# A change to a kernel

A Trainium2 kernel in Tile for eight cores. Each change is traced through the code before it is run; then its result is given, and at the end why.

## The inputs

From the reference program:

~~~python
D_MODEL = 1024
BATCH = 1
SEQ = 512
DEPTH = 2
N_A_LAYERS = DEPTH // 2
N_B_LAYERS = DEPTH - N_A_LAYERS
DN_ALPHA = (2.0 * DEPTH) ** 0.25
DN_BETA = (8.0 * DEPTH) ** -0.25
LN_EPS = 1e-5
FFN_DIM = int(math.ceil(8 * D_MODEL / 3 / 256)) * 256
SGU_HIDDEN = 4 * D_MODEL
SGU_HALF = SGU_HIDDEN // 2
SGU_GROUPS = 8
SGU_GROUP_DIM = SGU_HALF // SGU_GROUPS
SGU_CHUNK = 128
N_HEADS = 16
N_KV_GROUPS = 4
HEADS_PER_GROUP = N_HEADS // N_KV_GROUPS
HEAD_DIM = D_MODEL // N_HEADS
CMP_LEN = 32
CMP_STRIDE = 16
PHI_HIDDEN = 256
SEL_LEN = 64
SEL_TOP_N = 8
N_LOCAL_BLOCKS = 2
WINDOW = 512
NSA_Q_BLOCK = 32
N_KV_SLOTS = 6
REL_BUCKETS = 32
REL_MAX_DIST = 128
NEG = -1e30
kernel_name = 'yoco_gmlp_nsa_macaron_deepnorm'
_drawn_inputs = setup_float32
def setup_float32(seed: int = 0) -> dict:
    key = jax.random.key(0)
    ks = jax.random.split(key, 24)
    f32 = jnp.float32
    def nrm(k, shape, scale):
        return jax.random.normal(k, shape, f32) * scale
    kv_scale = jnp.array([1.0, DN_BETA, 1.0, DN_BETA, 1.0, DN_BETA], f32)[None, :, None]
    kv_w = (nrm(ks[13], (D_MODEL, N_KV_SLOTS, N_KV_GROUPS * HEAD_DIM), D_MODEL ** -0.5) * kv_scale)
    return {
        'x': nrm(ks[0], (BATCH, SEQ, D_MODEL), 1.0),
        'rel_table': nrm(ks[1], (REL_BUCKETS, N_HEADS), 0.5),
        'ln_g': 1.0 + nrm(ks[2], (DEPTH, 3, D_MODEL), 0.05),
        'ln_b': nrm(ks[3], (DEPTH, 3, D_MODEL), 0.02),
        'ffn_w1': nrm(ks[4], (DEPTH, 2, D_MODEL, FFN_DIM), D_MODEL ** -0.5),
        'ffn_w3': nrm(ks[5], (DEPTH, 2, D_MODEL, FFN_DIM), D_MODEL ** -0.5),
        'ffn_w2': nrm(ks[6], (DEPTH, 2, FFN_DIM, D_MODEL), DN_BETA * FFN_DIM ** -0.5),
        'sgu_w_in': nrm(ks[7], (N_A_LAYERS, D_MODEL, SGU_HIDDEN), D_MODEL ** -0.5),
        'sgu_ln_g': 1.0 + nrm(ks[8], (N_A_LAYERS, SGU_HALF), 0.05),
        'sgu_ln_b': nrm(ks[9], (N_A_LAYERS, SGU_HALF), 0.02),
        'sgu_w_s': nrm(ks[10], (N_A_LAYERS, SGU_GROUPS, SGU_CHUNK, SGU_CHUNK), 0.05),
        'sgu_b_s': 1.0 + nrm(ks[11], (N_A_LAYERS, SGU_GROUPS, SGU_CHUNK), 0.05),
        'sgu_w_out': nrm(ks[12], (N_A_LAYERS, SGU_HALF, D_MODEL), DN_BETA * SGU_HALF ** -0.5),
        'kv_w': kv_w.reshape(D_MODEL, N_KV_SLOTS * N_KV_GROUPS * HEAD_DIM),
        'cmp_pe': nrm(ks[14], (2, CMP_LEN, HEAD_DIM), 0.5),
        'cmp_w1': nrm(ks[15], (2, CMP_LEN * HEAD_DIM, PHI_HIDDEN), (CMP_LEN * HEAD_DIM) ** -0.5),
        'cmp_b1': nrm(ks[16], (2, PHI_HIDDEN), 0.02),
        'cmp_w2': nrm(ks[17], (2, PHI_HIDDEN, HEAD_DIM), PHI_HIDDEN ** -0.5),
        'nsa_w_qg': nrm(ks[18], (N_B_LAYERS, D_MODEL, N_HEADS * HEAD_DIM + 3 * N_HEADS), D_MODEL ** -0.5),
        'nsa_w_o': nrm(ks[19], (N_B_LAYERS, N_HEADS * HEAD_DIM, D_MODEL), DN_BETA * (N_HEADS * HEAD_DIM) ** -0.5),
    }
def setup_float32(seed=0):
    import zlib
    import numpy as np
    out = dict(_drawn_inputs(seed))
    spreads = {}
    factors = {'rel_table': 4.711,
     'sgu_ln_g': 21.43,
     'sgu_ln_b': 51.509,
     'sgu_b_s': 5.0,
     'cmp_b1': 24.036}
    for name, (base, spread) in spreads.items():
        noise = np.random.default_rng([zlib.crc32(name.encode()), seed]).standard_normal(out[name].shape)
        drawn = base * np.exp(spread * noise) if base else spread * noise
        out[name] = jnp.asarray(drawn.astype(out[name].dtype))
    for name, factor in factors.items():
        out[name] = (out[name] * factor).astype(out[name].dtype)
    return out
def setup_inputs():
    return {k: jnp.asarray(v).astype(jnp.bfloat16) for k, v in setup_float32(0).items()}
~~~

## The kernel

This version passes the check below. Parts that the changes do not touch are left out, as marked.

~~~python
import math
from contextlib import ExitStack
import ml_dtypes
import numpy as np
import concourse.bass as bass
from concourse import mybir
BF = mybir.dt.bfloat16
F32 = mybir.dt.float32
I32 = mybir.dt.int32
ACT = mybir.ActivationFunctionType
OP = mybir.AluOpType
AX = mybir.AxisListType
GROUPS = [list(range(8))]
ALPHA = 4.0 ** 0.25
EPS = 1e-5
NEG = -1e30
C8 = ("core_a", "core_b", "hbm")
NT = 3
KT = [(0, 128), (128, 128), (256, 96)]
def input_shard_spec():
    return {
        "ffn_w1": (None, None, None, C8),
        "ffn_w3": (None, None, None, C8),
        "ffn_w2": (None, None, C8, None),
        "sgu_ln_g": (None, C8),
        "sgu_ln_b": (None, C8),
        "sgu_w_s": (None, C8, None, None),
        "sgu_b_s": (None, C8, None),
        "sgu_w_out": (None, C8, None),
        "nsa_w_o": (None, C8, None),
    }
def _buckets():
    n = np.arange(512)
    nf = np.maximum(n, 1).astype(np.float32)
    large = 16 + (np.log(nf / np.float32(16)) / np.float32(math.log(8.0)) * np.float32(16)).astype(np.int32)
    return np.where(n < 16, n, np.minimum(large, 31))
def _onehot():
    oh = np.zeros((33, 1024), np.float32)
    bk = _buckets()
    for e in range(1024):
        d = 511 - e
        oh[bk[d] if d >= 0 else 32, e] = 1.0
    return oh.astype(ml_dtypes.bfloat16)
LAT = {"PE": 0.15, "ACT": 0.15, "DVE": 0.13, "POOL": 0.15, "SP": 0.0, "NET": 0.2}
PE_NS = 1.0 / 1.95e3
WARM_T0 = 0.6
EV_DVE = 400
PE_SUM = {(0, 0), (0, 3), (2, 0), (3, 3), (4, 0), (5, 2), (5, 3)}
POOL_LN = {(0, 2), (0, 3), (1, 0), (2, 2), (3, 0), (3, 2), (3, 3), (4, 0), (4, 2), (5, 0), (5, 1), (5, 2), (5, 3)}
T1 = 4
T2 = 0
T3 = 2
ORD = 0
ORDERS = (
    "f0 k0 x0 f1 k1 x1 p0 f2 k2 x2 t1 f3 k3 x3 c0 t2 a0 a1 a2 a3",
    "f0 k0 x0 f1 k1 x1 p0 t1 k2 k3 c0 t2 f2 x2 f3 x3 a0 a1 a2 a3",
    "f0 k0 x0 f1 k1 x1 f2 k2 x2 p0 t1 k3 c0 t2 f3 x3 a0 a1 a2 a3",
)
TAILS = ("t0 l0 l1 l2 l3", "l0 t0 l1 l2 l3", "l0 l1 t0 l2 l3", "l0 l1 l2 t0 l3", "l0 l1 l2 l3")
PSB = 1
WARM_COLS = 5000
HOLD = 47.0
EV_SPLIT = 1
X1 = 3
RATE = 0.22
PRI = {
    "a1p": -237, "a3": 40, "a3p": -86, "bias": 126, "c0": -46, "f00": -19, "f00p": 22, "f01": 25, "f01p": -61, "f02": 24,
    "f02p": -254, "f03": 102, "f03p": 89, "f10": 30, "f10p": 10, "f11p": 170, "f12": 558, "f13p": 164, "f20": -65, "f20p": -28,
    "f21": -32, "f21p": -21, "f22p": -221, "f23": 2, "f23p": 115, "f30": 217, "f30p": -216, "f31": 966, "f31p": -96, "f32": -89,
    "f32p": -58, "f33": -95, "f33p": 17, "k0": 133, "k1": 64, "k2": -72, "k3": 249, "p0": 71, "pre": 56, "si0": 95,
    "si1": -119, "si2": -146, "si3": 210, "so0": 206, "so1": -682, "so1p": -267, "so2": -32, "so2p": 62, "so3": -39, "so3p": -242,
    "t0": 89, "t1": -26, "t3": 51, "tab": 6, "x00": -103, "x02n": -279, "x03": -88, "x03n": 89, "x10": -461, "x10n": 29,
    "x11": -81, "x11n": 135, "x12": 47, "x13": 100, "x13n": 25, "x20": 17, "x20n": 113, "x21": 140, "x21n": -129, "x22": 59,
    "x22n": 89, "x23n": -28, "x30n": -39, "x31": 2, "x31n": 224, "x32": -718, "x32n": 223, "x33": -320, "x33n": 196, "x40": 196,
    "x41": 116, "x41n": -81, "x42": 127, "x42n": 126, "x43": -532, "x43n": -130, "x50": 348, "x50n": -511, "x51": -118, "x51n": -33,
    "x52": 97, "x52n": -179, "x53": 260, "x53n": 107,
}
class Buf:
    def __init__(self, pool, shape, dt, tag, bufs, space):
        self.pool, self.shape, self.dt, self.tag, self.bufs, self.space = pool, shape, dt, tag, bufs, space
        self.tile = None
        self.slot = 0
        self.nops = 0
        self.acc = {}
        self.live = False
    def t(self):
        if self.tile is None:
            if self.tag is None:
                self.tile = self.pool.tile(self.shape, self.dt, name=f"b{id(self) % 9973}_{len(Buf.made)}")
            else:
                tg = f"{self.tag}_{self.slot}"
                self.tile = self.pool.tile(self.shape, self.dt, name=tg, tag=tg, bufs=1)
            Buf.made.append(self)
        return self.tile
    def __getitem__(self, idx):
        return self.t()[idx]
    made = []
class Op:
    __slots__ = ("eng", "dur", "fn", "deps", "succ", "prio", "bufs", "ndep", "ready", "start", "fin", "ins", "kind", "gate", "on", "key", "lab", "cols")
class Sched:
    def __init__(self):
        self.ops = []
        self.lab = ""
        Buf.made = []
    def op(self, eng, dur, fn, r=(), w=(), kind=None):
        o = Op()
        o.eng, o.dur, o.fn, o.kind = eng, dur, fn, kind
        o.prio = len(self.ops)
        o.lab = self.lab
        o.key = o.prio + PRI.get(self.lab, 0)
        o.deps, o.succ, o.bufs, o.ins, o.gate, o.on = set(), [], [], None, None, None
        for acc, wr in [(a, False) for a in r] + [(a, True) for a in w]:
            b, k = acc if isinstance(acc, tuple) else (acc, None)
            if b not in o.bufs:
                o.bufs.append(b)
            pe = eng == "PE"
            for kk, (lw, rd) in list(b.acc.items()):
                if k is None or kk is None or kk == k:
                    if lw is not None:
                        o.deps.add(lw)
                    if wr:
                        o.deps.update(rd)
                elif b.space == "PS":
                    if lw is not None and (lw.eng == "PE") != pe:
                        o.deps.add(lw)
                    if wr:
                        o.deps.update(d for d in rd if (d.eng == "PE") != pe)
        for acc, wr in [(a, False) for a in r] + [(a, True) for a in w]:
            b, k = acc if isinstance(acc, tuple) else (acc, None)
            if wr:
                if k is None:
                    b.acc = {None: (o, set())}
                else:
                    b.acc[k] = (o, set())
            else:
                lw, rd = b.acc.get(k, (None, set()))
                rd.add(o)
                b.acc[k] = (lw, rd)
        o.deps.discard(o)
        for b in o.bufs:
            b.nops += 1
        for d in o.deps:
            d.succ.append(o)
        self.ops.append(o)
        return o
    def run(self, fast_until=9.0):
        INF = 1e18
        engs = ["PE", "ACT", "DVE", "POOL", "SP"]
        free = dict.fromkeys(engs, 0.0)
        free["ACT"] = 0.1
        free["POOL"] = 1.1
        pend = {e: [] for e in engs}
        slots = {}
        dma_free = 0.0
        load_next = 0.0
        hs = 2.0
        remaining = {}
        for o in self.ops:
            o.ndep = len(o.deps)
            o.ready = 0.0
            for b in o.bufs:
                remaining[b] = b.nops
        order = []
        def push(o):
            for e in (["ACT", "DVE"] if o.eng == "EV" else [o.eng]):
                pend[e].append(o)
        for o in self.ops:
            if o.ndep == 0:
                push(o)
        bank = {}
        def avail(o, e):
            t = o.ready
            if e != "PE":
                for b in o.bufs:
                    if b.space == "PS":
                        for e2, f in bank.get(b, {}).items():
                            if e2 != e:
                                t = max(t, f + LAT[e2])
            for b in o.bufs:
                if b.tag is None or b.live:
                    continue
                fr = slots.setdefault((id(b.pool), b.tag), [(0.0, k) for k in range(b.bufs)])
                if not fr:
                    return INF
                t = max(t, min(fr)[0])
            return t
        n = len(self.ops)
        done = 0
        while done < n:
            best = None
            for e in engs:
                if not pend[e]:
                    continue
                if e == "SP":
                    o = min(pend[e], key=lambda o: o.prio)
                    a = avail(o, e)
                    c = (max(a, free[e], load_next, dma_free - 2.2, o.gate or 0.0), o.key, e, o)
                else:
                    av = [(avail(o, e), o) for o in pend[e]]
                    m = min(a for a, _ in av)
                    if m >= INF:
                        continue
                    t = max(free[e], m)
                    o = min((o for a, o in av if a <= t + 1e-9), key=lambda o: o.key + (EV_DVE if o.eng == "EV" and e == "DVE" else 0))
                    if o.eng == "EV":
                        oth = "DVE" if e == "ACT" else "ACT"
                        if max(free[oth], avail(o, oth)) < t - 1e-9:
                            continue
                    c = (t, o.key, e, o)
                if c[0] >= INF:
                    continue
                if best is None or c[:2] < best[:2]:
                    best = c
            if best is None:
                raise RuntimeError("scheduler stuck: " + str({e: len(p) for e, p in pend.items()}))
            t, _, e, o = best
            for p in pend.values():
                if o in p:
                    p.remove(o)
            o.start, o.on = t, e
            dur = o.dur[e] if isinstance(o.dur, dict) else o.dur
            for b in o.bufs:
                if b.tag is not None and not b.live:
                    fr = slots[(id(b.pool), b.tag)]
                    b.slot = min(fr)[1]
                    fr.remove(min(fr))
                    b.live = True
            if o.kind == "load" and e != "SP":
                d0 = max(dma_free, t + 1.05)
                dma_free = d0 + dur
                o.fin = dma_free + 0.9
                free[e] = t + 0.65
            elif o.kind == "load":
                d0 = max(dma_free, t + 1.05)
                dma_free = d0 + dur
                o.fin = dma_free + 0.9
                free[e] = t + 0.62
                load_next = t + (0.0 if t < fast_until else dur * 0.36 / RATE)
            elif o.kind == "net":
                trig = max(t, hs)
                d0 = max(dma_free, trig + 0.42)
                dma_free = d0 + dur
                o.fin = dma_free + 0.3
                free[e] = trig + 0.16
                hs = max(free[e] + 0.4, dma_free) + 0.27
            else:
                o.fin = t + dur
                free[e] = o.fin
                if e == "POOL":
                    hs = max(hs, o.fin + 0.67)
            lat = LAT[e]
            for b in o.bufs:
                if b.space == "PS" and e != "PE":
                    bank.setdefault(b, {})[e] = o.fin
            for b in o.bufs:
                remaining[b] -= 1
                if remaining[b] == 0 and b.tag is not None:
                    slots[(id(b.pool), b.tag)].append((o.fin + lat, b.slot))
            for s in o.succ:
                s.ndep -= 1
                s.ready = max(s.ready, o.fin + (0.0 if (s.eng == e and e == "PE") else lat))
                if s.ndep == 0:
                    push(s)
            order.append(o)
            done += 1
        order.sort(key=lambda o: (o.start, o.prio))
        return order
def kernel(tc, ins, outs):
    nc = tc.nc
    pid = nc.partition_id()
    with ExitStack() as es:
        W = es.enter_context(tc.sbuf_pool(name="weights", bufs=1))
        SB = es.enter_context(tc.sbuf_pool(name="work", bufs=2))
        PS = es.enter_context(tc.psum_pool(name="ps", bufs=2))
        K = Kern(tc, nc, ins, outs[0], pid, W, SB, PS)
        K.build()
        K.emit()
class Kern:
    def __init__(self, tc, nc, ins, out, pid, W, SB, PS):
        self.tc, self.nc, self.ins, self.out, self.pid = tc, nc, ins, out, pid
        self.W, self.SB, self.PS = W, SB, PS
        self.s = Sched()
        self.hold = 0.0
        self.V, self.S, self.T, self.G = nc.vector, nc.scalar, nc.tensor, nc.gpsimd
    def wb(self, shape, dt=BF, tag=None, bufs=1):
        return Buf(self.W, shape, dt, tag, bufs, "SB")
    def sb(self, tag, shape, dt=BF, bufs=2):
        return Buf(self.SB, shape, dt, tag, bufs, "SB")
    def ps(self, tag, shape=(128, 512), dt=F32):
        tag, n = ("ot", 2 - PSB) if tag == "ot" else ("m", 5 + PSB)
        return Buf(self.PS, list(shape), dt, tag, n, "PS")
    def load(self, buf, dst, src, nbytes, run=1024, key=None, eng="SP"):
        def fn(e):
            return (self.nc.sync if eng == "SP" else self.nc.scalar).dma_start(out=dst(), in_=src)
        eff = 1.0 if run >= 512 else 512.0 / run
        o = self.s.op(eng, nbytes * eff / 0.36e6, fn, w=[(buf, key)], kind="load")
        o.gate = self.hold
        return o
    def mm(self, steps, n, r, w, cols=None):
        def fn(e):
            i = None
            for (o, l, rh, st, sp) in steps:
                i = self.T.matmul(o(), l(), rh(), start=st, stop=sp)
            return i
        o = self.s.op("PE", len(steps) * max(n * PE_NS + 0.001, 0.026 if cols is None else 0.061), fn, r=r, w=w)
        o.cols = len(steps) * (n if cols is None else cols)
        return o
    def tr(self, steps, n, r, w, cols=None):
        def fn(e):
            i = None
            for (o, a, idt) in steps:
                i = self.T.transpose(o(), a(), idt())
            return i
        o = self.s.op("PE", len(steps) * max(n * PE_NS + 0.001, 0.026 if cols is None else 0.061), fn, r=r, w=w)
        o.cols = len(steps) * (n if cols is None else cols)
        return o
    def dve(self, n, fn, r, w, rate=1):
        return self.s.op("DVE", 0.07 + n / 960.0 / rate, lambda e: fn(self.V), r=r, w=w)
    def act(self, n, fn, r, w, psum=True):
        return self.s.op("ACT", (0.05 if psum else 0.095) + n / 1200.0, lambda e: fn(self.S), r=r, w=w)
    def evac(self, n, dst, src, r, w, scale=None, eng="EV"):
        def fn(e):
            if e == "ACT":
                if scale is None:
                    return self.S.copy(dst(), src())
                return self.S.activation(dst(), src(), ACT.Copy, scale=float(scale))
            if scale is None:
                return self.V.tensor_copy(dst(), src())
            return self.V.tensor_scalar(out=dst(), in0=src(), scalar1=float(scale), scalar2=None, op0=OP.mult)
        return self.s.op(eng, {"ACT": 0.05 + n / 1200.0, "DVE": 0.07 + n / 960.0}, fn, r=r, w=w)
    def flex(self, dur, fa, fv, r, w):
        return self.s.op("EV", dur, lambda e: fa(self.S) if e == "ACT" else fv(self.V), r=r, w=w)
    def net(self, dst, dst_ap, src, src_ap, nbytes, stream, **pat):
        def fn(e):
            d, a = dst_ap(), src_ap()
            with self.tc.collective(replica_groups=GROUPS, shared_outs=[d], sems=1, stream=stream) as cc:
                (sem,) = cc.sems
                inc = cc.remote_dma_broadcast_einops(d, a, remote_sem=sem, **pat)
                cc.wait_inc(sem, inc, acquire=[d])
        return self.s.op("POOL", nbytes * 8 / 0.36e6, fn, r=[src], w=[dst], kind="net")
    def emit(self):
        order = self.warm(self.s.run())
        tc = self.tc
        E = mybir.EngineType
        info = mybir.DependencyInfo(mybir.DependencyClass.Sync, mybir.DependencyReason.SCHED_ONLY)
        pes = []
        with tc.manual_schedule(engines={E.PE, E.DVE, E.Activation, E.Pool, E.SP}):
            for o in order:
                i = o.fn(o.on)
                o.ins = i
                if o.on == "PE":
                    if o.kind != "fill":
                        pes.append(o)
                elif o.kind == "load" and o.start > 9.0:
                    g = None
                    for p in reversed(pes):
                        if p.fin + 0.2 <= o.start:
                            g = p
                            break
                    if g is not None:
                        tc.add_manual_dep(i.ins, g.ins.ins.name, info, reason="pace loads")
    def warm(self, order):
        n = [0]
        def fn(e):
            n[0] += 1
            return self.T.matmul(
                self.fill[:, 0:128], self.zw[:, 0:128], self.zw[:, 0:128], start=n[0] == 1, stop=n[0] == 1,
                skip_group_check=n[0] > 1,
            )
        out, t, hist = [], WARM_T0, []
        step = 128 * PE_NS
        for o in order:
            if o.on == "PE":
                gap = o.start - t
                while hist and hist[0][0] < o.start - 3.4:
                    hist.pop(0)
                have = sum(c for _, c in hist)
                if gap > 0.12 and have < WARM_COLS:
                    for j in range(int(gap * 0.8 / step)):
                        f = Op()
                        f.on, f.eng, f.kind, f.fn, f.start, f.prio, f.fin = "PE", "PE", "fill", fn, t + j * step, -1, t + (j + 1) * step
                        out.append(f)
                        hist.append((f.start, 128))
                t = o.fin
                hist.append((o.start, o.cols))
        out += order
        out.sort(key=lambda o: (o.start, o.prio))
        return out
    def build(self):
        self.const()
        self.start()
        self.load_ffn(0)
        self.table(ACT.Silu if T1 else ACT.Gelu)
        self.load_small()
        self.load_sgu()
        self.load_cmp()
        self.load_ffn(1)
        N = range(4)
        self.hX, self.res, self.hL = [None] * 4, [None] * 4, [None] * 4
        def lab(n):
            self.s.lab = n
        for q in N:
            if q and q == T1:
                self.table(ACT.Gelu)
            if q == 0:
                lab("t0")
                self.xt(0)
                lab("tr")
                self.res_prep()
            if q == 0:
                for i in range(1, 4):
                    lab(f"t{i}")
                    self.spread(i, self.res[i])
            lab(f"f0{q}")
            a = self.ffn(0, q)
            lab("pre")
            if q == 0:
                self.vec_prep()
            if q == 1:
                self.sgu_prep()
            lab(f"x0{q}")
            self.exchange(q, a, 0)
        if T1 == 4:
            self.table(ACT.Gelu)
        lab("")
        A = [None] * 4
        for q in range(5):
            if q < 4:
                lab(f"si{q}")
                A[q] = self.sgu_in(q)
            if q == 0:
                lab("bias")
                self.bias_prep()
                self.hold = HOLD
                self.load_kv()
                self.load_ffn(2)
                self.load_cw()
                self.load_attn()
                self.load_ffn(3)
            if q > 0:
                lab(f"so{q - 1}")
                a = self.sgu_out(q - 1, *A[q - 1])
                lab(f"x1{q - 1}")
                self.exchange(q - 1, a, 1)
        for q in N:
            if q == T2:
                self.table(ACT.Silu)
            lab(f"f1{q}")
            a = self.ffn(1, q)
            lab(f"x2{q}")
            self.exchange(q, a, 2)
        for w in ORDERS[ORD].split() + TAILS[T3].split():
            k, q = w[:-1], int(w[-1])
            lab({"f": "f2", "x": "x3", "l": "f3"}.get(k, k) + str(q))
            if k == "f":
                A[q] = self.ffn(2, q)
            elif k == "k":
                self.kv(q)
            elif k == "x":
                self.exchange(q, A[q], 3)
            elif k == "p":
                self.cmp_prep()
            elif k == "c":
                self.compress()
            elif k == "t":
                self.table((ACT.Silu, ACT.Gelu, ACT.Exp)[q])
            elif k == "a":
                a = self.attn(q)
                lab(f"x4{q}")
                self.exchange(q, a, 4)
            else:
                a = self.ffn(3, q)
                lab(f"x5{q}")
                self.exchange(q, a, 5, gather=False)
                self.store(q)
    def const(self):
        nc = self.nc
        self.ident = self.wb([128, 128])
        self.zw, self.zwb = self.W.tile([128, 256], BF, name="zw"), Buf(None, None, None, None, 1, "X")
        self.onesm, self.ones1 = self.wb([128, 128]), self.wb([128, 128])
        self.s.op("DVE", 0.1, lambda e: self.V.memset(self.ones1[:], 1.0), w=[self.ones1])
        self.s.op(
            "POOL", 0.4,
            lambda e: self.G.affine_select(
                out=self.ident[:], in_=self.ones1[:], pattern=[[1, 128]], compare_op=OP.is_equal, fill=0.0, base=0,
                channel_multiplier=-1,
            ),
            r=[self.ones1], w=[self.ident],
        )
        self.aident = self.wb([128, 128])
        self.dve(
            128, lambda V: V.tensor_scalar(out=self.aident[:], in0=self.ident[:], scalar1=ALPHA, scalar2=None, op0=OP.mult),
            [self.ident], [self.aident],
        )
        self.fill = self.PS.tile([128, 256], F32, name="fill", tag="fill", bufs=1)
        self.s.op("DVE", 0.1, lambda e: self.V.memset(self.zw[:], 0.0), w=[self.zwb])
        self.s.op("DVE", 0.1, lambda e: self.V.memset(self.onesm[:], 1.0 / 1024), w=[self.onesm])
    def table(self, func):
        if not hasattr(self, "tab"):
            self.tab, self.gd = Buf(None, None, None, None, 1, "X"), self.wb([128, 1])
        self.func, self.s.lab = func, "tab"
        self.s.op("ACT", 1.4, lambda e: self.S.activation(self.gd[:], self.zw[:, 0:1], func), r=[self.zwb], w=[self.gd, self.tab])
    def start(self):
        x, pid = self.ins["x"], self.pid
        self.x = [self.sb("fin", [128, 8, 1024], BF, 1)]
        self.xo = self.wb([64, 1024])
        self.load(self.x[0], lambda: self.x[0][:, 0, :], x[0, 0:128, :], 262144, 2048)
    def load_x2(self):
        x, pid = self.ins["x"], self.pid
        for h in range(4):
            self.load(self.xo, lambda h=h: self.xo[16 * h:16 * h + 16, :], x[0, bass.ds(pid * 16 + 128 * h, 16), :], 32768, 2048, key=h)
    def load_ffn(self, n):
        l, k = divmod(n, 2)
        if n == 0:
            self.w13, self.w2 = [], []
        w = self.wb([128, 8, 704], BF, "w13", 3)
        w2 = self.wb([128, 3, 1024], BF, "w2", 3)
        self.w13.append(w)
        self.w2.append(w2)
        ng = 2 if n == 0 else 4
        for i, (h, m3, nm) in enumerate((h, m3, nm) for m3, nm in ((0, "ffn_w1"), (1, "ffn_w3")) for h in range(ng)):
            if n == 0 and i == X1:
                self.load_x2()
            if True:
                sl = slice(8 // ng * h, 8 // ng * (h + 1))
                self.load(
                    w, lambda w=w, sl=sl, m3=m3: w[:, sl, m3 * 352:m3 * 352 + 352],
                    self.ins[nm][l, k, sl.start * 128:sl.stop * 128, :].rearrange("(c p) f -> p c f", p=128),
                    90112 * 8 // ng, 704, key=(m3, h), eng="ACT" if n == 0 and h == 0 else "SP",
                )
        if n == 0 and X1 == 4:
            self.load_x2()
        for j, (o, m) in enumerate(KT):
            self.load(w2, lambda j=j, m=m: w2[0:m, j, :], self.ins["ffn_w2"][l, k, o:o + m, :], m * 2048, 2048, key=j)
    def load_small(self):
        ins, pid, nc = self.ins, self.pid, self.nc
        self.rows = self.wb([102, 128])
        R = self.rows
        self.load(R, lambda: R[0:48, :], ins["ln_g"][:, :, :].rearrange("a b (c p) -> (a b c) p", p=128), 12288, 256, key=0)
        self.load(R, lambda: R[48:96, :], ins["ln_b"][:, :, :].rearrange("a b (c p) -> (a b c) p", p=128), 12288, 256, key=1)
        self.load(R, lambda: R[96:98, :], ins["sgu_ln_g"][0, :].rearrange("(c p) -> c p", p=128), 512, 256, key=2)
        self.load(R, lambda: R[98:100, :], ins["sgu_ln_b"][0, :].rearrange("(c p) -> c p", p=128), 512, 256, key=3)
        self.load(
            R, lambda: R[100:102, :], ins["cmp_b1"][bass.ds(pid % 2, 1), :].rearrange("k (c p) -> (k c) p", p=128), 512, 256, key=4
        )
    def load_sgu(self):
        ins, pid, nc = self.ins, self.pid, self.nc
        self.wu, self.wv = self.wb([128, 8, 256]), self.wb([128, 8, 256])
        win = ins["sgu_w_in"]
        for w, off in ((self.wv, 2048), (self.wu, 0)):
            for h in range(4):
                self.load(
                    w, lambda w=w, h=h: w[:, 2 * h:2 * h + 2, :],
                    win[0, h * 256:(h + 1) * 256, bass.ds(pid * 256 + off, 256)].rearrange("(c p) f -> p c f", p=128),
                    131072, 512, key=h,
                )
        self.ws, self.bsrow = self.wb([128, 128]), self.wb([1, 128])
        self.load(self.ws, lambda: self.ws[:], ins["sgu_w_s"][0, 0, :, :], 32768, 256)
        self.load(self.bsrow, lambda: self.bsrow[:], ins["sgu_b_s"][0, :, :], 256, 256)
        self.wso = self.wb([128, 2, 1024])
        for j in range(2):
            self.load(self.wso, lambda j=j: self.wso[:, j, :], ins["sgu_w_out"][0, j * 128:(j + 1) * 128, :], 262144, 2048, key=j)
    def load_kv(self):
        ins, pid, nc = self.ins, self.pid, self.nc
        self.kvw = self.wb([128, 8, 5, 64])
        g64 = (pid // 2) * 64
        for j, o in enumerate([(pid % 2) * 256, 512, 1024, 768, 1280]):
            self.load(
                self.kvw, lambda j=j: self.kvw[:, :, j, :],
                ins["kv_w"][:, bass.ds(g64 + o, 64)].rearrange("(c p) f -> p c f", p=128), 131072, 128, key=j,
            )
    def load_cmp(self):
        ins, pid, nc = self.ins, self.pid, self.nc
        self.oneh, self.relc, self.valid = self.wb([33, 1024]), self.wb([33, 2]), self.wb([128, 1], F32)
        od = nc.inline_tensor(_onehot(), name="oneh_d")
        vd = nc.inline_tensor((np.arange(128) >= 31).astype(np.float32).reshape(128, 1), name="valid_d")
        self.load(self.oneh, lambda: self.oneh[:], od[:], 67584, 2048)
        self.load(self.valid, lambda: self.valid[:], vd[:], 8192, 512)
        self.s.op("DVE", 0.1, lambda e: self.V.memset(self.relc[32:33, :], NEG), w=[(self.relc, 1)])
        self.load(self.relc, lambda: self.relc[0:32, :], ins["rel_table"][:, bass.ds(pid * 2, 2)], 2048, 512, key=0)
    def load_cw(self):
        ins, pid, nc = self.ins, self.pid, self.nc
        self.cw1, self.cw2, self.perow = self.wb([128, 16, 256]), self.wb([128, 2, 64]), self.wb([16, 128])
        own = bass.ds(pid % 2, 1)
        for q in range(8):
            self.load(
                self.cw1, lambda q=q: self.cw1[:, 2 * q:2 * q + 2, :],
                ins["cmp_w1"][own, q * 256:(q + 1) * 256, :].rearrange("k (l p) f -> p (k l) f", p=128), 131072, 512, key=q,
            )
        self.load(self.cw2, lambda: self.cw2[:], ins["cmp_w2"][own, :, :].rearrange("k (j p) f -> p (k j) f", p=128), 32768, 128)
        self.load(
            self.perow, lambda: self.perow[:], ins["cmp_pe"][own, :, :].rearrange("k (l a) d -> (k l) (a d)", a=2), 4096, 256
        )
    def load_attn(self):
        ins, pid, nc = self.ins, self.pid, self.nc
        self.wqg, self.wo = self.wb([128, 8, 134]), self.wb([128, 1024])
        self.load(
            self.wqg, lambda: self.wqg[:, :, 0:128],
            ins["nsa_w_qg"][0, :, bass.ds(pid * 128, 128)].rearrange("(c p) f -> p c f", p=128), 262144, 256, key=0,
        )
        self.load(
            self.wqg, lambda: self.wqg[:, :, 128:134],
            ins["nsa_w_qg"][0, :, bass.ds(pid * 6 + 1024, 6)].rearrange("(c p) f -> p c f", p=128), 32768, 128, key=1,
        )
        self.load(self.wo, lambda: self.wo[:], ins["nsa_w_o"][0, :, :], 262144, 2048)
    def xt(self, q):
        hx = self.sb(f"h{q}", [128, 8, 128], BF, 1)
        self.hX[q] = hx
        px = self.ps("ff", (128, 8, 128), BF)
        self.tr(
            [
                (lambda c=c: px[:, c, :], lambda c=c: self.x[0][:, 0, c * 128:(c + 1) * 128], lambda: self.ident[:])
                for c in range(8)
            ],
            128, r=[self.x[0], self.ident], w=[px],
        )
        for g in range(2):
            self.evac(
                512, lambda g=g: hx[:].rearrange("p r (t c) -> p c (r t)", c=8)[:, 4 * g:4 * g + 4],
                lambda g=g: px[:, 4 * g:4 * g + 4, :], r=[px], w=[(hx, g)],
            )
    def res_prep(self):
        po = self.ps("o", (128, 8, 64), BF)
        self.tr(
            [
                (lambda c=c: po[:, c, :], lambda c=c: self.xo[:, c * 128:(c + 1) * 128], lambda: self.ident[0:64, 0:64])
                for c in range(8)
            ],
            64, r=[self.xo, self.ident], w=[po],
        )
        for q in range(4):
            y = self.sb(f"y{q}", [128, 16, 8], BF, 2)
            self.evac(128, lambda y=y: y[:].rearrange("p t c -> p c t"), lambda q=q: po[:, :, q * 16:(q + 1) * 16], r=[po], w=[y])
            self.res[q] = y
    def rhs(self, hx, c):
        return hx[:].rearrange("p r (t c) -> p (r t) c", c=8)[:, :, c]
    def vec_prep(self):
        self.vt, self.vtf, self.vg = self.wb([128, 102]), self.wb([128, 102], F32), self.wb([128, 102], F32)
        pv = self.ps("pt", (128, 102), BF)
        self.tr([(lambda: pv[:], lambda: self.rows[:], lambda: self.ident[0:102, 0:102])], 102, r=[self.rows, self.ident], w=[pv])
        self.dve(102, lambda V: V.tensor_copy(self.vt[:], pv[:]), r=[pv], w=[self.vt])
        self.dve(102, lambda V: V.tensor_copy(self.vtf[:], self.vt[:]), r=[self.vt], w=[self.vtf])
        self.dve(
            102, lambda V: V.tensor_scalar(out=self.vg[:], in0=self.vt[:], scalar1=0.375, scalar2=None, op0=OP.mult),
            r=[self.vt], w=[self.vg],
        )
    def exchange(self, q, snd, ln, gather=True):
        pe, pool = (ln, q) in PE_SUM, (ln, q) in POOL_LN
        r8 = self.sb(f"r8_{q}", [128, 8, 128], BF, 1)
        self.net(
            r8, lambda: r8[:], snd, lambda: snd[:].rearrange("p s c t -> p s (c t)"), 32768, f"s{q}",
            rearrange="R p S f -> S p R f",
        )
        zz, res = self.sb("zz", [128, 8, 2, 16], BF, 2), self.res[q]
        if pe:
            zp = self.ps("o")
            self.mm(
                [(lambda: zp[:, 0:128], lambda: self.aident[:], lambda: res[:].rearrange("p t c -> p c t"), True, False)],
                128, [res, self.aident], [zp],
            )
            self.mm(
                [(lambda: zp[:, 0:128], lambda: self.ident[:], lambda s=s: r8[:, s], False, s == 7) for s in range(8)],
                128, [r8, self.ident], [zp],
            )
            self.evac(
                128, lambda: zz[:, :, 0, :], lambda: zp[:, 0:128].rearrange("p (c t) -> p c t", t=16), [zp], [(zz, 0)],
            )
            self.act(
                128, lambda S: S.activation(zz[:, :, 1, :], zp[:, 0:128].rearrange("p (c t) -> p c t", t=16), ACT.Square),
                [zp], [(zz, 1)],
            )
        else:
            self.vsum(r8, zz, res)
        st = self.ps("pt")
        self.mm(
            [
                (lambda: st[:, 0:32], lambda: self.onesm[:], lambda c=c: zz[:, c].rearrange("p a t -> p (a t)"), c == 0, c == 7)
                for c in range(8)
            ],
            32, r=[zz, self.onesm], w=[st],
        )
        msq, var = self.sb("msq", [128, 16], F32, 2), self.sb("var", [128, 16], F32, 2)
        self.act(16, lambda S: S.activation(msq[:], st[:, 0:16], ACT.Square), [st], [msq])
        self.dve(
            16,
            lambda V: V.scalar_tensor_tensor(
                out=var[:], in0=st[:, 16:32], scalar=EPS, in1=msq[:], op0=OP.add, op1=OP.subtract
            ),
            [st, msq], [var],
        )
        mu = self.sb("mu", [128, 16], F32, 2)
        if pool:
            self.act(16, lambda S: S.copy(mu[:], st[:, 0:16]), [st], [mu])
        rstd = self.rsqrt(var, [128, 16])
        self.s.lab = f"x{ln}{q}n"
        zc, zg, zr = (self.sb(k, [128, 8, 16], F32, 2) for k in ("zc", "zg", "zr"))
        two = lambda fn, r, w: self.s.op("POOL", 0.39, lambda e: fn(self.G), r=r, w=w) if pool else self.dve(128, fn, r, w)
        two(
            lambda V: V.tensor_tensor(
                out=zc[:], in0=zz[:, :, 0, :], in1=(mu if pool else st)[:, 0:16].unsqueeze(1).to_broadcast([128, 8, 16]), op=OP.subtract
            ),
            [zz, mu if pool else st], [zc],
        )
        two(
            lambda V: V.tensor_tensor(
                out=zg[:], in0=zc[:], in1=self.vg[:, ln * 8:ln * 8 + 8].unsqueeze(2).to_broadcast([128, 8, 16]), op=OP.mult
            ),
            [zc, self.vg], [zg],
        )
        self.dve(
            128,
            lambda V: V.tensor_tensor(out=zr[:], in0=zg[:], in1=rstd[:].unsqueeze(1).to_broadcast([128, 8, 16]), op=OP.mult),
            [zg, rstd], [zr],
        )
        y = self.sb(f"y{q}", [128, 16, 8], BF, 2)
        self.dve(
            128,
            lambda V: V.tensor_tensor(
                out=y[:].rearrange("p t c -> p c t"), in0=zr[:], in1=self.vt[:, 48 + ln * 8:56 + ln * 8].unsqueeze(2).to_broadcast([128, 8, 16]), op=OP.add
            ),
            [zr, self.vt], [y],
        )
        self.res[q] = y
        if not gather:
            return
        self.spread(q, y)
    def spread(self, q, y):
        hn = self.sb(f"h{q}", [128, 8, 128], BF, 1)
        self.net(
            hn, lambda: hn[:], y, lambda: y[:].rearrange("p t c -> p (t c)"), 32768, f"s{q}", repeat="R p f -> S p R f"
        )
        self.hX[q] = hn
# ... lines 733 to 809 left out
    def ffn(self, n, q):
        silu = self.func == ACT.Silu
        hid, hx = self.sb("hid", [128, 3, 128], BF, 2), self.hX[q]
        w13, w2 = self.w13[n], self.w2[n]
        first = n == 0 and q == 0
        def glu(dst, key, m, pf, N, N0):
            sx = self.sb("sx", [128, 256], F32, 3)
            if silu:
# ... lines 818 to 828 left out
            self.dve(
                N, lambda V: V.tensor_tensor(out=dst(), in0=sx[0:m, 0:N], in1=pf[0:m, N0:N0 + N], op=OP.mult), [sx, pf], [key]
            )
        def body():
# ... lines 833 to 1075 left out
    def compress(self):
# ... lines 1077 to 1102 left out
        self.net(cr, lambda: cr[:], cs, lambda: cs[:], 8192, "c", repeat="R p f -> S p R f")
        g2 = (self.pid // 2) * 2
        vT = self.wb([64, 32])
        self.dve(
            32, lambda V: V.tensor_copy(self.kcT[:], cr[:, bass.ds(g2, 1), :].rearrange("p r f -> p (r f)")), [cr], [self.kcT]
        )
        self.dve(
            32, lambda V: V.tensor_copy(vT[:], cr[0:64, bass.ds(g2 + 1, 1), :].rearrange("p r f -> p (r f)")), [cr], [vT]
        )
        pt = self.ps("pt", (32, 64), BF)
        self.tr([(lambda: pt[:], lambda: vT[:], lambda: self.ident[0:64, 0:64])], 64, [vT, self.ident], [pt])
        self.dve(64, lambda V: V.tensor_copy(self.vz[0:31, 64:128], pt[0:31, :]), [pt], [self.vz])
    def bias_prep(self):
# ... lines 1116 to 1124 left out
        for a in range(2):
            dr = self.nc.dram_tensor(f"skew{a}", [128 * 1024], BF)
            drb = Buf(None, None, None, None, 1, "D")
            self.s.op(
                "SP", 0.8,
                lambda e, dr=dr, a=a: self.nc.sync.dma_start(
                    out=dr[:].rearrange("(a p f) -> a p f", a=1, f=1024), in_=ue[a:a + 1, :].unsqueeze(1).to_broadcast([1, 128, 1024])
# ... lines 1132 to 1134 left out
            self.s.op(
                "SP", 0.8,
                lambda e, dr=dr, a=a: self.nc.sync.dma_start(
                    out=self.TB[a][:], in_=dr[127:127 + 128 * 1023].rearrange("(p f) -> p f", f=1023)[:, 0:896]
# ... lines 1139 to 1141 left out
    def attn(self, ti):
# ... lines 1143 to 1195 left out
        P = {}
        for a in range(2):
            sets = [[1, 2]] if 2 * n <= 512 else [[1], [2]]
            for bs in sets:
                sp = self.ps("s")
                steps = []
                for x, b in enumerate(bs):
                    K = (self.KS, self.KW)[b - 1]
# ... lines 1204 to 1229 left out
        D = []
        for a in range(2):
# ... lines 1232 to 1252 left out
            for b in (1, 2):
# ... lines 1254 to 1265 left out
                self.mm(
                    [
                        (
                            lambda ot=ot: ot[:, 0:128],
                            lambda kb=kb, b=b, a=a: self.VZ[:, kb, b - 1, 64 - 64 * a:192 - 64 * a],
                            lambda kb=kb, PT=PT: PT[:, kb * 128:(kb + 1) * 128],
                            a == 0 and b == 1 and kb == 0, False,
                        )
                        for kb in range(nb)
# ... lines 1275 to 1290 left out
        OT = self.sb("OT", [128, 128], BF, 2)
        self.evac(128, lambda: OT[:], lambda: ot[:, 0:128], [ot], [OT])
        return self.project([(lambda c: self.wo[:, c * 128:(c + 1) * 128], lambda: OT[:], [OT, self.wo])], None)
    def store(self, q):
        yt = self.res[q]
        py, yo, fin = self.ps("o", (16, 8, 128), BF), self.sb("yo", [16, 1024], BF, 2), self.sb("fin", [16, 8, 1024], BF, 1)
# ... lines 1297 to 1306 left out
        self.s.op(
            "SP", 0.75,
            lambda e: self.nc.sync.dma_start(
                out=self.out[0, q * 128:(q + 1) * 128, :].rearrange("(r t) f -> t r f", t=16), in_=fin[:]
# ... lines 1311 to 1314 left out
~~~

## The check

Each version is built for the chip and then run in the instruction-level simulator with its race detector on. The run must end, and the outputs must be finite and agree with the reference within bounds. A version can fail by a data race, a semaphore race, a deadlock, NaN or inf, wrong values, a read of memory that it has not written, or a refusal by the build. The simulator fills memory that was never written with NaN and refuses most reads of bytes that still belong to an earlier tile. Tile gives a tile its slot at its first write; tiles of one tag take their slots in the order in which the code first writes them, while other ready work may be reordered; a deadlock over slots is found when the kernel is built. The race detector takes semaphore waits and drains, with what follows from them, as order. Queue order serves between TensorE's matmuls and transposes, except in the row-tile case below; on another engine it does not order a compute instruction's write after an earlier compute instruction's read, whatever the distance. It also counts as data races, when nothing orders them, two engines on one PSUM bank and 32-partition quadrant, reads included; two matmuls from different row tiles of one tiling mode into one bank and quadrant; and two Pool instructions in which different Q7 cores both read or both write the same 16 partitions, the cores being counted from each operand's start partition. A wait on an engine's compute instruction covers its earlier compute instructions. Most reads of SBUF or PSUM bytes last written under another tensor's name are refused, padding included.

## Change 1, to the kernel above

~~~diff
--- before.py
+++ after.py
@@ -61,7 +61,7 @@
 WARM_COLS = 5000
 HOLD = 47.0
 EV_SPLIT = 1
-X1 = 3
+X1 = 0
 RATE = 0.22
 PRI = {
     "a1p": -237, "a3": 40, "a3p": -86, "bias": 126, "c0": -46, "f00": -19, "f00p": 22, "f01": 25, "f01p": -61, "f02": 24,
@@ -508,7 +508,10 @@
     def load_x2(self):
         x, pid = self.ins["x"], self.pid
         for h in range(4):
-            self.load(self.xo, lambda h=h: self.xo[16 * h:16 * h + 16, :], x[0, bass.ds(pid * 16 + 128 * h, 16), :], 32768, 2048, key=h)
+            self.load(
+                self.xo, lambda h=h: self.xo[16 * h:16 * h + 16, :], x[0, bass.ds(pid * 16 + 128 * h, 16), :], 32768, 2048,
+                key=h, eng="SP",
+            )
     def load_ffn(self, n):
         l, k = divmod(n, 2)
         if n == 0:
@@ -528,8 +531,6 @@
                     self.ins[nm][l, k, sl.start * 128:sl.stop * 128, :].rearrange("(c p) f -> p c f", p=128),
                     90112 * 8 // ng, 704, key=(m3, h), eng="ACT" if n == 0 and h == 0 else "SP",
                 )
-        if n == 0 and X1 == 4:
-            self.load_x2()
         for j, (o, m) in enumerate(KT):
             self.load(w2, lambda j=j, m=m: w2[0:m, j, :], self.ins["ffn_w2"][l, k, o:o + m, :], m * 2048, 2048, key=j)
     def load_small(self):
~~~

### Trace

1. Hunks in order.
   - `X1 = 3` becomes `X1 = 0`: moves the call of `load_x2` inside `load_ffn(0)`; touches the position of four loads into `self.xo` ([64, 1024] BF, pool `weights`, untagged).
   - `load_x2`: the `self.load` call is re-wrapped, with `eng="SP"` added.
   - `load_ffn`: the `if n == 0 and X1 == 4: self.load_x2()` branch is removed.

2. Does `load_x2` still run exactly once? For n = 0, `ng = 2`, and the enumerate runs over m3 in (0, 1) and h in (0, 1): i = 0 is (w1, h0), 1 is (w1, h1), 2 is (w3, h0), 3 is (w3, h1). Before, `if n == 0 and i == X1` fired at i = 3, ahead of the last w3 half. Now it fires at i = 0, ahead of the first w1 half. For n = 1, 2, 3 the test `n == 0` is false. So it runs once, and the removed `X1 == 4` branch was dead with 3 and is dead with 0.

3. Is `self.xo` made before the call? `build` calls `self.const()`, `self.start()`, then `self.load_ffn(0)`; `start` has `self.xo = self.wb([64, 1024])`. The Buf exists. `self.pid` comes from the constructor.

4. Does `eng="SP"` alter anything? `def load(..., key=None, eng="SP")` already defaults to it, and `fn` takes `self.nc.sync` for it. The call's other arguments are unchanged: rows `pid * 16 + 128 * h`, at most 7*16 + 384 + 15 = 511, inside 512; destination rows 16h to 16h+15, h = 3 ending at 63. Identical operands.

5. Which engine queue order results? In `run`, SP picks `min(pend[e], key=lambda o: o.prio)`, so the order of creation rules. `start` creates x[0] first. Then come four xo loads, then w1 h0 (eng ACT), w1 h1 (SP), w3 h0 (ACT), w3 h1 (SP), then w2. SP was: x0, w1h1, xo×4, w3h1, w2; now it is x0, xo×4, w1h1, w3h1, w2. ACT still has the two h = 0 loads, because `h == 0` does not depend on X1.

6. Could the new order stall SP? A pended SP op with minimum prio whose `avail` is INF would give `c[0] >= INF` and block the queue. The xo loads have `b.tag is None`, so they take no slot. `w13` and `w2` have 3 slots each; load_ffn(0) and (1) take two. The first loads wait on nothing. load_ffn(3) is the fourth tile and needs the first `w13` released, as before; the release comes from `ffn`'s reads, partly left out, but its place among the ops is not altered.

7. The prio numbers: every op's `prio` is `len(self.ops)`, and `key = prio + PRI.get(lab, 0)`. Four xo ops move ahead of three ffn loads; the total count stays the same, so every op after the loop over w1 and w3 has the same prio and key. The ACT h0 loads shift by four. The label is "" at that time. Does ACT select differently? At the start ACT holds only the two loads and the table activation, whose prio follows the w2 loads. The table waits on the zw memset, and the loads have smaller keys.

8. Timing changes: the modelled `dma_free` moves by four 32 KiB transfers, about 0.09 us each, and SP issues four more at 0.62 us before w1h1, delaying w1h1 by about 2.5 us; `t < fast_until` leaves `load_next = t`. The first matmuls shift later in the model, so the static order of other ops may change. Can a changed order break it? Ops are emitted in start order, and `succ` start only after their deps finish, so the emitted order is topological. Slots are per-tag with explicit indices, and a slot is reused only after `remaining[b] == 0`, in emitted order. Tile adds the semaphores from accesses.

9. Could the net ops be ordered differently across cores? All cores run one program; `pid` enters only addresses. The four `spread` streams s0 to s3 and `exchange` keep one stream per q, ordered by data: `spread(i, self.res[i])` before `exchange(i)` through `hX`. The r8 and h buffers are written remotely; the reuse of r8_q by the next exchange on stream sq must follow the peers' reads. Before a peer sends the next exchange on q it has received the gather, which each core sends after reading its r8. That chain is data-bound, not schedule-bound.

10. Warm-up fills: `warm` inserts matmuls into gaps, only into `self.fill`, its own tag and bank. More gap before f00 yields more fills; `start=n[0] == 1` holds for the first. They read `self.zw`, and the zw memset precedes: DVE emits at about 0.1–0.3, fills begin at `WARM_T0 = 0.6`. That start does not depend on X1. A fill between accumulation steps of another group is in another bank, so no `first_mm` clears a live group's bits.

11. The reader of xo: `res_prep` transposes `self.xo[:, c * 128:(c + 1) * 128]` with `r=[self.xo, self.ident]`, key None, so all four keyed loads are deps. Earlier loading only brings this forward. Its `po` takes an `m` slot of 6; `y{q}` has 2 buffers, the first write each. If res_prep runs before xt(0)'s transposes on PE, x[0] was issued first anyway, and both are independent.

12. Pacing: `o.start > 9.0` loads get a manual dep on an earlier emitted PE op. A few loads may cross 9.0, but the dep always points backward to an op already in `pes`, emitted before, with `fin + 0.2 <= o.start`; a backward edge closes no cycle.

13. Weighing: the change reorders four loads at the head of the SP queue and deletes a dead branch. The riskiest access is `res_prep`'s read of xo, closed by `r=[self.xo, self.ident]` over all four keys; the remaining exposure is a reshuffled static schedule, which the dependency lists cover. The forecast is a pass, probably a little slower at the start.

Verdict before the run: it passes the check (chance of passing: 93 in 100).

### Result

The version passed the check.

## Why change 1 passed

A near version read memory that it had not written, or went out of bounds:

~~~text
concourse.bass_interp.WorkerFailure: Worker process crashed during simulation: 1 (exit code 1), 2 (exit code 1), 3 (exit code 1), 4 (exit code 1), 5 (exit code 1), 6 (exit code 1), 7 (exit code 1), 8 (exit code 1)
Worker 1 raised ValueError: b7406_7_130: access pattern [[16384, 4], [1, 16384]] at element offset 0, with 2-byte elements, spans bytes [0, 32768) of each partition, counted from the tensor's first byte there, but the tensor's bytes there are [0, 2048). On trn2 a run past the end does not wrap into the next partition: it lands on whatever is allocated after the tensor in the same one. Keep the access inside the tensor, or allocate one tensor that covers the whole range
[cut]
~~~

From that version to this one:

~~~diff
--- before.py
+++ after.py
@@ -508,8 +508,9 @@
     def load_x2(self):
         x, pid = self.ins["x"], self.pid
-        self.load(
-            self.xo, lambda: self.xo[:].rearrange("(h t) f -> h t f", h=4),
-            x[0, :, :].rearrange("(h n) f -> h n f", h=4)[:, bass.ds(pid * 16, 16), :], 131072, 2048,
-        )
+        for h in range(4):
+            self.load(
+                self.xo, lambda h=h: self.xo[16 * h:16 * h + 16, :], x[0, bass.ds(pid * 16 + 128 * h, 16), :], 32768, 2048,
+                key=h, eng="SP",
+            )
     def load_ffn(self, n):
         l, k = divmod(n, 2)
~~~

Most easily broken is the SBUF destination of the four `self.xo` loads that `X1 = 0` moves ahead of the first `ffn_w1` half. `load_x2` keeps `for h in range(4)` and `self.xo[16 * h:16 * h + 16, :]`, so each load's dim 0 is 16 partitions (0–15 up to 48–63) and its free dim is 1024 elements, the tile's 2048-byte row. The passing kernel held the same four loads; the change re-wraps them, names the default `eng="SP"` and moves their place in the queue.

The near version used one load with destination `self.xo[:].rearrange("(h t) f -> h t f", h=4)`. There `t` steps whole partitions in a later dim. The message gives `[[16384, 4], [1, 16384]]`: four entries in dim 0 and a run of 16 × 1024 elements, bytes [0, 32768) against a tensor of [0, 2048). The message prints only the name `b7406_7_130`, but the tile is `xo`: its load is the only access that differs between the two versions, and `h=4` over 64 rows of 1024 elements gives exactly that pattern.

The deciding rule is the Trainium skill's, on the DMA page, and the message agrees: a DMA takes the SBUF partition from dim 0 only, and later steps run on inside that partition. Data for `res_prep` is covered separately: `r=[self.xo, self.ident]` places its transposes after all four keyed loads in the emitted order, and Tile adds the wait.

On a chip. No chip run of this version is shown, and a pass in the simulator leaves that open.

The trace in hindsight. The forecast was right. Step 4 decided it: `x` rows end at 511 of 512, destination rows at 63 of 64, and the operands are those of the passing code. It did not ask which dim carries the partition, the rule the near run broke, and step 13 named the `res_prep` read as riskiest instead.

One figure falls short: step 8's 2.5 us counts only 4 × 0.62 = 2.48. In `run` the term `dma_free - 2.2`, after the two ACT loads, holds the second xo load until about 1.67 us instead of 1.24, so w1h1 starts at about 3.53 us instead of 0.62, a delay of about 2.9 us; the verdict does not turn on it. The other recounts hold: 32768 / 0.36e6 is 0.09 us, six `m` slots.

The result settles step 8's doubt about a reshuffled static schedule, and steps 9 and 10 on streams and fills, for the simulator only. Step 6 leaned in part on the left-out lines of `ffn`. Step 13's "probably a little slower" is a guess, not run.

To carry over. When a DMA load into an SBUF tile is merged, split or moved, check that only dim 0 of the SBUF-side pattern steps partitions and that the later dims stay inside one row; do the blocking with separate loads or on the DRAM side.
